# Rework of the opening phase (adaLN column sums, activation splits, first weight unit), of how the second half's Strassen operands are kept in DRAM, and of prefetch timing around the output projection

A Trainium2 kernel in Tile, reviewed for correctness before it was run.

## The reference

~~~python
import jax, jax.numpy as jnp
from jax import lax
import numpy as np
D_MODEL = 2048
BATCH = 1
SEQ = 1024
DEPTH = 1
GRID_W = 64
CTX_LEN = 256
N_MIXERS = 2
N_HEADS = 16
HEAD_DIM = D_MODEL // N_HEADS
NA_MAX_ROWS = 8
NA_COLS = 16
CONV_WIDTH = 3
N_EXPERTS = 16
EC_FACTOR = 2
D_FF_EXPERT = D_MODEL // 2
N_MOD = 6
RMS_EPS = 1e-6
NEG_INF = -1e30
N_CONV_LAYERS = (DEPTH + N_MIXERS - 1) // N_MIXERS
N_NA_LAYERS = DEPTH // N_MIXERS
kernel_name = "hybrid_shortconv_natten_ecmoe_dit"
def rmsnorm(x, g):
    xf = x.astype(jnp.float32)
    y = xf * lax.rsqrt(jnp.mean(xf * xf, axis=-1, keepdims=True) + RMS_EPS)
    return (y * g.astype(jnp.float32)).astype(x.dtype)
def modulate(h, shift, scale):
    return h * (1 + scale[:, None]) + shift[:, None]
def depthwise_conv(u, w):
    pad = CONV_WIDTH // 2
    return lax.conv_general_dilated(u, w[:, None, :], (1,), [(pad, pad)],
                                    dimension_numbers=('NWC', 'WIO', 'NWC'),
                                    feature_group_count=u.shape[-1])
def short_conv_mixer(h, w_in, w_conv, w_out):
    b_gate, c_gate, u = jnp.split(h @ w_in, 3, axis=-1)
    return (b_gate * depthwise_conv(c_gate * u, w_conv)) @ w_out
def project_heads(h, w):
    B, N, _ = h.shape
    n = w.shape[-1] // D_MODEL
    return (h @ w).reshape(B, N, n, N_HEADS, HEAD_DIM)
def context_self_attention(q, k, v):
    s = jnp.einsum('bqhd,bkhd->bhqk', q, k).astype(jnp.float32) * (HEAD_DIM ** -0.5)
    p = jax.nn.softmax(s, axis=-1).astype(v.dtype)
    return jnp.einsum('bhqk,bkhd->bqhd', p, v)
def neighbourhood_attention(q, k, v, k_ctx, v_ctx, rpb):
    B, S, H, Dh = q.shape
    rows = S // GRID_W
    kh = min(NA_MAX_ROWS, rows)
    kw = NA_COLS
    n_loc = kh * GRID_W
    scale = Dh ** -0.5
    q_rows = q.reshape(B, rows, GRID_W, H, Dh).transpose(1, 0, 2, 3, 4)
    kg = k.reshape(B, rows, GRID_W, H, Dh)
    vg = v.reshape(B, rows, GRID_W, H, Dh)
    col = jnp.arange(GRID_W)
    col_start = jnp.clip(col - kw // 2, 0, GRID_W - kw)
    col_in = (col[None, :] >= col_start[:, None]) & (col[None, :] < col_start[:, None] + kw)
    col_mask = jnp.broadcast_to(col_in[:, None, :], (GRID_W, kh, GRID_W)).reshape(GRID_W, n_loc)
    dc_idx = jnp.clip(col[None, :] - col[:, None] + NA_COLS - 1, 0, 2 * NA_COLS - 2)
    row_ids = jnp.arange(rows)
    row_start = jnp.clip(row_ids - kh // 2, 0, rows - kh)
    def one_row(args):
        q_r, r, s0 = args
        k_blk = lax.dynamic_slice_in_dim(kg, s0, kh, axis=1).reshape(B, n_loc, H, Dh)
        v_blk = lax.dynamic_slice_in_dim(vg, s0, kh, axis=1).reshape(B, n_loc, H, Dh)
        dr_idx = s0 + jnp.arange(kh) - r + NA_MAX_ROWS - 1
        bias = rpb[:, dr_idx][:, :, dc_idx]
        bias = bias.transpose(0, 2, 1, 3).reshape(H, GRID_W, n_loc).astype(jnp.float32)
        s_loc = jnp.einsum('bqhd,bkhd->bhqk', q_r, k_blk).astype(jnp.float32) * scale + bias
        s_loc = jnp.where(col_mask, s_loc, NEG_INF)
        s_ctx = jnp.einsum('bqhd,bkhd->bhqk', q_r, k_ctx).astype(jnp.float32) * scale
        p = jax.nn.softmax(jnp.concatenate([s_loc, s_ctx], axis=-1), axis=-1).astype(v.dtype)
        return (jnp.einsum('bhqk,bkhd->bqhd', p[..., :n_loc], v_blk)
                + jnp.einsum('bhqk,bkhd->bqhd', p[..., n_loc:], v_ctx))
    out = lax.map(one_row, (q_rows, row_ids, row_start))
    return out.transpose(1, 0, 2, 3, 4).reshape(B, S, H * Dh)
def expert_choice_moe(h, w_router, w1, w3, w2):
    B, N, D = h.shape
    cap = max(1, EC_FACTOR * N // N_EXPERTS)
    aff = jax.nn.softmax((h @ w_router).astype(jnp.float32), axis=-1)
    g, idx = lax.top_k(aff.transpose(0, 2, 1), cap)
    xe = jax.vmap(lambda hb, ib: hb[ib])(h, idx)
    a = jnp.einsum('becd,edf->becf', xe, w1)
    u = jnp.einsum('becd,edf->becf', xe, w3)
    y = jnp.einsum('becf,efd->becd', jax.nn.silu(a) * u, w2) * g[..., None].astype(h.dtype)
    bidx = jnp.arange(B)[:, None, None]
    return jnp.zeros_like(h).at[bidx, idx].add(y)
def setup_inputs(seed: int = 0) -> dict:
    key = jax.random.key(seed)
    ks = jax.random.split(key, 20)
    D, F, E = D_MODEL, D_FF_EXPERT, N_EXPERTS
    nrm = jax.random.normal
    return {
        'x': nrm(ks[0], (BATCH, SEQ, D), jnp.float32),
        'c': nrm(ks[1], (BATCH, D), jnp.float32),
        'ctx': nrm(ks[2], (BATCH, CTX_LEN, D), jnp.float32),
        'c_ctx': nrm(ks[3], (D,), jnp.float32),
        'w_ada': nrm(ks[4], (DEPTH, D, N_MOD * D), jnp.float32) * (0.5 * D ** -0.5),
        'b_ada': nrm(ks[5], (DEPTH, N_MOD * D), jnp.float32) * 0.01,
        'norm_g': 1.0 + 0.02 * nrm(ks[6], (DEPTH, 2, D), jnp.float32),
        'conv_w_in': nrm(ks[7], (N_CONV_LAYERS, D, 3 * D), jnp.float32) * D ** -0.5,
        'conv_w': nrm(ks[8], (N_CONV_LAYERS, CONV_WIDTH, D), jnp.float32) * CONV_WIDTH ** -0.5,
        'conv_w_out': nrm(ks[9], (N_CONV_LAYERS, D, D), jnp.float32) * D ** -0.5,
        'attn_w_qkv': nrm(ks[10], (N_NA_LAYERS, D, 3 * D), jnp.float32) * D ** -0.5,
        'attn_w_out': nrm(ks[11], (N_NA_LAYERS, D, D), jnp.float32) * D ** -0.5,
        'attn_rpb': 0.1 * nrm(ks[12], (N_NA_LAYERS, N_HEADS, 2 * NA_MAX_ROWS - 1, 2 * NA_COLS - 1), jnp.float32),
        'w_router': nrm(ks[13], (DEPTH, D, E), jnp.float32) * D ** -0.5,
        'w1': nrm(ks[14], (DEPTH, E, D, F), jnp.float32) * D ** -0.5,
        'w3': nrm(ks[15], (DEPTH, E, D, F), jnp.float32) * D ** -0.5,
        'w2': nrm(ks[16], (DEPTH, E, F, D), jnp.float32) * F ** -0.5,
        'final_g': 1.0 + 0.02 * nrm(ks[17], (D,), jnp.float32),
    }
def reference(x, c, ctx, c_ctx, w_ada, b_ada, norm_g, conv_w_in, conv_w, conv_w_out,
              attn_w_qkv, attn_w_out, attn_rpb, w_router, w1, w3, w2, final_g):
    B, S, D = x.shape
    Nc = ctx.shape[1]
    silu_c = jax.nn.silu(c)
    silu_cc = jax.nn.silu(c_ctx)[None]
    for i in range(DEPTH):
        last = i == DEPTH - 1
        j = i // N_MIXERS
        sh1, sc1, g1, sh2, sc2, g2 = jnp.split(silu_c @ w_ada[i] + b_ada[i], N_MOD, axis=-1)
        csh1, csc1, cg1, csh2, csc2, cg2 = jnp.split(silu_cc @ w_ada[i] + b_ada[i], N_MOD, axis=-1)
        hx = modulate(rmsnorm(x, norm_g[i, 0]), sh1, sc1)
        hc = modulate(rmsnorm(ctx, norm_g[i, 0]), csh1, csc1)
        if i % N_MIXERS == 0:
            yx = short_conv_mixer(hx, conv_w_in[j], conv_w[j], conv_w_out[j])
            yc = None if last else short_conv_mixer(hc, conv_w_in[j], conv_w[j], conv_w_out[j])
        else:
            qkv_x = project_heads(hx, attn_w_qkv[j])
            if last:
                kv_c = project_heads(hc, attn_w_qkv[j][:, D_MODEL:])
                k_c, v_c = kv_c[:, :, 0], kv_c[:, :, 1]
                yc = None
            else:
                qkv_c = project_heads(hc, attn_w_qkv[j])
                q_c, k_c, v_c = qkv_c[:, :, 0], qkv_c[:, :, 1], qkv_c[:, :, 2]
                yc = context_self_attention(q_c, k_c, v_c).reshape(B, Nc, D) @ attn_w_out[j]
            yx = neighbourhood_attention(qkv_x[:, :, 0], qkv_x[:, :, 1], qkv_x[:, :, 2],
                                         k_c, v_c, attn_rpb[j]) @ attn_w_out[j]
        x = x + g1[:, None] * yx
        x = x + g2[:, None] * expert_choice_moe(modulate(rmsnorm(x, norm_g[i, 1]), sh2, sc2),
                                               w_router[i], w1[i], w3[i], w2[i])
        if not last:
            ctx = ctx + cg1[:, None] * yc
            ctx = ctx + cg2[:, None] * expert_choice_moe(modulate(rmsnorm(ctx, norm_g[i, 1]), csh2, csc2),
                                                         w_router[i], w1[i], w3[i], w2[i])
    return rmsnorm(x, final_g)
_drawn_inputs = setup_inputs
def setup_inputs(seed=0):
    import zlib
    import numpy as np
    out = dict(_drawn_inputs(seed))
    spreads = {}
    factors = {'b_ada': 3.645, 'norm_g': 3.933, 'final_g': 2.823}
    for name, (base, spread) in spreads.items():
        noise = np.random.default_rng([zlib.crc32(name.encode()), seed]).standard_normal(out[name].shape)
        drawn = base * np.exp(spread * noise) if base else spread * noise
        out[name] = __import__('jax').numpy.asarray(drawn.astype(out[name].dtype))
    for name, factor in factors.items():
        out[name] = (out[name] * factor).astype(out[name].dtype)
    return out
~~~

## The kernel before

This version passed the check below.

Parts that the change does not touch are left out, as marked.

~~~python
from contextlib import ExitStack
import concourse.bass as bass
import concourse.tile as tile
from concourse import mybir
from concourse._compat import with_exitstack
F32 = mybir.dt.float32
F32R = mybir.dt.float32r
BF16 = mybir.dt.bfloat16
I32 = mybir.dt.int32
AF = mybir.ActivationFunctionType
OP = mybir.AluOpType
AX = mybir.AxisListType
P = 128
N = 1024
D = 2048
E = 16
F = 1024
CAP = 128
NC_ = N // P
KD = D // P
KF = F // P
EPS = 1e-6
TAGS = {"s": 28, "p": 7, "w": 4, "c": 4, "a": 6}
NQ = 4
# ... lines 25 to 27 left out
def hybrid_layer(ctx: ExitStack, tc: tile.TileContext, x, c, w_ada, b_ada, norm_g, w_in, w_conv, w_out,
# ... lines 29 to 32 left out
    consts = ctx.enter_context(tc.tile_pool(name="consts", bufs=1))
    slots = ctx.enter_context(tc.tile_pool(name="slots", bufs=4))
    scratch = ctx.enter_context(tc.tile_pool(name="scratch", bufs=1, space=bass.MemoryType.DRAM))
    psum = ctx.enter_context(tc.tile_pool(name="psum", bufs=2, space=bass.MemoryType.PSUM))
    ctx.enter_context(tc.manual_schedule())
    def slot(dtype=F32, name="s", tag="s"):
        return slots.tile([P, 1024], dtype, name=name, tag=tag, bufs=TAGS[tag])
    def own(tag, dtype=F32, name=None):
        return slot(dtype, name or tag, {"y": "c", "xg": "w"}[tag])
    part_n = [None]
    def part(name):
        if part_n[0] is None:
            return slot(F32R, name, "p")
        part_n[0] = (part_n[0] + 1) % 9
        return slot(F32R, name, "p" if part_n[0] < 7 else "a")
    def acc_bank():
        return psum.tile([P, 512], F32, name="acc", tag="acc", bufs=6)
    def tr_bank():
        return psum.tile([P, 512], F32, name="tr", tag="tr", bufs=2)
    mm = nc.tensor.matmul
    def v3(t, b=128):
        return t.rearrange("p (a b) -> p a b", b=b)
    def split(raw, hi=None, lo=None):
        hi = part("hi") if hi is None else hi
        lo = part("lo") if lo is None else lo
        nc.scalar.copy(hi, raw)
        nc.vector.tensor_sub(lo, raw, hi.bitcast(F32))
        return hi, lo
    def rsqrt(y, v):
        nc.gpsimd.tensor_tensor(y, v, mhalf.to_broadcast([P, v.shape[1]]), op=OP.pow)
    ident = consts.tile([P, P], F32, name="ident")
    iot = consts.tile([P, P], F32, name="iot")
    nc.gpsimd.iota(iot, pattern=[[1, P]], base=0, channel_multiplier=-1, allow_small_or_imprecise_dtypes=True)
    nc.vector.tensor_scalar(ident, iot, 0.0, None, op0=OP.is_equal)
    before = consts.tile([P, P], BF16, name="before")
    nc.vector.tensor_scalar(before, iot, 0.0, None, op0=OP.is_gt)
    ones_b = consts.tile([P, P], BF16, name="ones_b")
    nc.vector.memset(ones_b, 1.0)
    ones = consts.tile([P, 1], F32, name="ones")
    nc.vector.memset(ones, 1.0)
    ones_row = consts.tile([1, P], F32, name="ones_row")
    nc.vector.memset(ones_row, 1.0)
    mhalf = consts.tile([P, 1], F32, name="mhalf")
    nc.vector.memset(mhalf, -0.5)
    slot_ids = iot
    nc.gpsimd.iota(slot_ids, pattern=[[1, P]], base=0, channel_multiplier=0, allow_small_or_imprecise_dtypes=True)
    work = ctx.enter_context(ExitStack())
    wp = work.enter_context(tc.tile_pool(name="work", bufs=2))
# ... lines 81 to 85 left out
    wr = consts.tile([P, KD, E], F32, name="wr")
    nc.scalar.dma_start(wr, dram(w_router, 0, [E, P], [P * E, KD], [1, E]))
    cols = consts.tile([P, P], F32, name="cols")
    silu_c = consts.tile([P, KD], F32, name="silu_c")
    ng1, ng2 = cols[:, 16:32], cols[:, 32:48]
    ba1 = cols[:, 96:112]
    ba2 = cols[:, 112:128]
    def wc(i, j):
        return cols[:, 48 + 16 * i + j:49 + 16 * i + j]
    rows2 = slot(name="rows2", tag="w")[:16, :P]
    nc.scalar.dma_start(rows2, dram(final_g, 0, [P, 16], [1, P]))
    fgc = consts.tile([P, KD], F32, name="fgc")
    def columns():
        ps = tr_bank()
        nc.tensor.transpose(ps[:, :P], rows, ident)
        nc.vector.tensor_copy(cols, ps[:, :P])
        nc.scalar.activation(silu_c, cols[:, 0:16], AF.Silu)
        nc.vector.tensor_scalar(cols[:, 112:128], cols[:, 112:128], 1.0, None, op0=OP.add)
        ps = tr_bank()
        nc.tensor.transpose(ps[:, :16], rows2, ident[:16, :16])
        nc.vector.tensor_copy(fgc, ps[:, :16])
    g2c = consts.tile([P, KD], F32, name="g2c")
    def spread(dst, col, b):
        ps = tr_bank()
        for i in range(4):
            nc.tensor.transpose(ps[:, i * P:(i + 1) * P], col[:, 4 * b + i:4 * b + i + 1].to_broadcast([P, P]), ident)
        nc.scalar.copy(dst, ps)
    G1 = consts.tile([P, KD], F32, name="G1")
    S1 = consts.tile([P, KD], F32, name="S1")
    G2 = consts.tile([P, KD], F32, name="G2")
    S2 = consts.tile([P, KD], F32, name="S2")
    wa_raw = {}
    def wa_load(i, tag):
        g, r = divmod(i, 8)
        t = slot(name="wa", tag=tag) if isinstance(tag, str) else tag
        if g < 8:
            for a in range(2):
                nc.sync.dma_start(t[:, a * 512:(a + 1) * 512].rearrange("p (m b) -> p m b", m=2),
                                  dram(w_ada, (2 * r + a) * P * 6 * D + g * 256, [6 * D, P], [D, 2], [1, 256]))
        else:
            m, q = divmod(g, 4)
            col = m * D + q * 512
            if r == 0:
                a = wp.tile([P, 512], F32, name="ada_acc") if g < 20 else slot(name="ada_acc")[:, :512]
                nc.gpsimd.memset(a, 0.0)
                nc.gpsimd.dma_start(a[0:1], dram(b_ada, col, [512, 1], [1, 512]))
                wa_acc[g] = a
            nc.sync.dma_start(v3(t, 512), dram(w_ada, r * 2 * P * 6 * D + col, [6 * D, P], [P * 6 * D, 2], [1, 512]))
        wa_raw[i] = t
    wa_acc, wa_ps = {}, {}
    def wa_part(i, a, on_pe=()):
        g, r = divmod(i, 8)
        if r == 0 and a == 0 and g < 8:
            wa_acc[g] = wp.tile([P, 512], F32, name="ada_acc")
            if on_pe:
                wa_ps[g] = tr_bank()
        acc = wa_acc[g]
        t = v3(wa_raw[i], 512)
        k = 2 * r + a
        if k in on_pe:
            mm(wa_ps[g][0:1], silu_c[:, k:k + 1], t[:, a], start=k == on_pe[0], stop=k == on_pe[-1])
        elif k == 0 and g < 8:
            nc.vector.tensor_scalar(acc, t[:, a], silu_c[:, k:k + 1], None, op0=OP.mult)
        else:
            nc.vector.scalar_tensor_tensor(acc, t[:, a], silu_c[:, k:k + 1], acc, op0=OP.mult, op1=OP.add)
        if a == 1:
            wa_raw.pop(i)
# ... lines 153 to 155 left out
    mods = scratch.tile([1, D], F32, name="mods")
    def wa_sum(g):
        acc = wa_acc.pop(g)
        m, q = divmod(g, 4)
        if m == 2:
# ... lines 161 to 163 left out
            nc.scalar.copy(row, ps[0:1])
            nc.gpsimd.dma_start(mods[:, q * 512:(q + 1) * 512], row)
            return
        row = wa_ps.pop(g, None)
        if row is not None:
            r_sb = slot(name="wa_row", tag="w")[0:1, :512]
            nc.scalar.copy(r_sb, row[0:1])
        ps = tr_bank()
        for b in range(4):
            c = slice(b * P, (b + 1) * P)
            mm(ps[:, b:b + 1], acc[:, c], ones, start=b == 0, stop=row is None, skip_group_check=True)
            if row is not None:
                mm(ps[:, b:b + 1], r_sb[:, c], ones[0:1], start=False, stop=True, skip_group_check=True)
        if g < 8:
            d2 = slice(2 * g, 2 * g + 2)
            nc.vector.tensor_add(S1[:, d2], ps[:, 0:2], ba1[:, d2])
            nc.vector.tensor_add(G1[:, d2], ps[:, 2:4], ba2[:, d2])
            nc.vector.tensor_mul(G1[:, d2], G1[:, d2], ng1[:, d2])
            return
        s = slice(4 * q, 4 * q + 4)
        if m == 4:
            nc.vector.scalar_tensor_tensor(G2[:, s], ps[:, :4], 1.0, ng2[:, s], op0=OP.add, op1=OP.mult)
        else:
            nc.vector.tensor_copy((S2 if m == 3 else g2c)[:, s], ps[:, :4])
    wa_n = [32, 32]
    wa_bufs, sums = [], []
    def wa_ahead(n, upto):
        while wa_n[0] < min(wa_n[1] + n, upto):
            i = wa_n[0]
            if i % 8 == 0 and len(wa_acc) > 1 and sums:
                wa_sum(sums.pop(0)[0])
            wa_load(i, "a" if i < 112 else "s" if i >= 160 else wa_bufs[i % len(wa_bufs)])
            wa_n[0] += 1
    def wa_half(i, a, ahead, upto):
        wa_part(i, a)
        if a:
# ... lines 200 to 202 left out
            wa_ahead(ahead, upto)
    def sum_step():
        for e in sums:
            e[1] -= 1
        if sums and sums[0][1] <= 0:
            wa_sum(sums.pop(0)[0])
    def wa_next(upto, ahead):
        sum_step()
        i = wa_n[1]
        if i < upto:
# ... lines 213 to 216 left out
    for c_ in range(NC_):
        xrow.append([slot(name="xrow") for _ in range(2)])
        for hf in range(2):
            nc.sync.dma_start(xrow[c_][hf], x[c_ * P:(c_ + 1) * P, hf * 1024:(hf + 1) * 1024])
    LA1 = 8
    for i in range(LA1):
        wa_load(i, "s")
    ss = consts.tile([P, NC_, 4], F32, name="ss")
    xT = {}
    xs = scratch.tile([8, P, N], F32, name="xs")
    rb = slot(name="rb", tag="a")
    def x_stats(c_):
# ... lines 229 to 232 left out
        nc.vector.tensor_add(v, ss[:, c_, 0:1], ss[:, c_, 1:2])
        nc.vector.tensor_scalar(v, v, 1.0 / D, EPS, op0=OP.mult, op1=OP.add)
        rsqrt(ss[:, c_, 3:4], v)
    def x_spread(c_):
# ... lines 237 to 245 left out
    def xt_at(c_, q):
        if c_ % 2 == 0:
            xT[q, c_ // 2] = slot(name="xT", tag=("c", "a", "p", "p")[q])
        return v3(xT[q, c_ // 2], 256)[:, :, (c_ % 2) * P:(c_ % 2 + 1) * P]
    def x_first(c_, pss):
        for q in range(2):
            nc.vector.tensor_tensor(xt_at(c_, q), v3(pss[q]),
                                    rb[:, None, c_ * P:(c_ + 1) * P].to_broadcast([P, 4, P]), op=OP.mult)
    def x_second(c_):
        for q in (2, 3):
            t = xt_at(c_, q)
            ps = x_transpose(c_, q)
            if q == 2:
                nc.scalar.copy(t, v3(ps))
            else:
                nc.vector.tensor_copy(t, v3(ps))
            if c_ % 2:
                nc.gpsimd.dma_start(xs[4 * q - 8:4 * q - 4, :, (c_ - 1) * P:(c_ + 1) * P].rearrange("k p t -> p k t"),
                                    v3(xT.pop((q, c_ // 2)), 256))
    x_stats(0)
    columns()
# ... lines 267 to 275 left out
    S = {}
    def cols_of(j):
        return S1[:, j:j + 1], G1[:, j:j + 1]
    def h_start(j):
        out_ = []
        for k in (2 * j, 2 * j + 1):
            b, g = cols_of(k)
            t = slot(name="hT", tag="s" if j < 2 else "c")
            for i in range(4):
                nc.scalar.activation(t[:, i * 256:(i + 1) * 256], v3(xT[k // 4, i], 256)[:, k % 4], AF.Identity,
                                     bias=b, scale=g)
            out_.append(t)
        if j % 2:
            for i in range(4):
                xT.pop((j // 2, i))
        return out_
    KEYS = {1: 0, 2: 1, 4: 2, 3: 3, 5: 4, 6: 5, 7: 6}
    sd = scratch.tile([4, 14, P, 512], F32, name="sd")
    def sd_at(j, k0, part, k1=None):
        a = 2 * KEYS[k0] + part
        b = a + 1 if k1 is None else 2 * KEYS[k1] + part
        return dram(sd, ((j - 4) * 14 + a) * P * 512, [512, P], [(b - a) * P * 512, 2], [1, 512])
    def job(j):
        L, H = slice(0, 512), slice(512, 1024)
        tt = []
        def load():
            for k in (2 * j, 2 * j + 1):
                t = slot(name="hT", tag="a")
                nc.sync.dma_start(t, xs[k - 8])
                tt.append(t)
        def scale(i):
            nc.vector.tensor_mul(tt[i], tt[i], rb)
        def modulate():
            for k, t in zip((2 * j, 2 * j + 1), tt):
                b, g = cols_of(k)
                nc.scalar.activation(t, t, AF.Identity, bias=b, scale=g)
            t = slot(F32R, "sa", "a")
            nc.scalar.copy(t[:, L], tt[0][:, L])
            nc.vector.tensor_sub(t[:, H], tt[0][:, L], t[:, L].bitcast(F32))
            nc.gpsimd.dma_start(sd_at(j, 1, 0), v3(t.bitcast(F32), 512))
        def both(i, k0, k1):
            hi, lo = split(tt[i], slot(F32R, "sh", "a"), slot(F32R, "sl", "a"))
            for part, t in enumerate((hi, lo)):
                nc.gpsimd.dma_start(sd_at(j, k0, part, k1), v3(t.bitcast(F32), 512))
        def op(o, d, a, b):
            (di, ds), (ai, as_), (bi, bs) = d, a, b
            nc.vector.tensor_tensor(tt[di][:, ds], tt[ai][:, as_], tt[bi][:, bs], op=o)
        eL, eH, oL, oH = (0, L), (0, H), (1, L), (1, H)
        return load, [(1.3, lambda: scale(0)), (1.3, lambda: scale(1)), (0.7, modulate), (1.3, lambda: both(1, 2, 4)),
                      (0.7, lambda: op(OP.add, oH, eH, oH)), (0.7, lambda: op(OP.subtract, eH, eL, eH)),
                      (0.7, lambda: op(OP.subtract, eL, oH, eL)), (0.7, lambda: op(OP.subtract, oL, oL, eL)),
                      (1.3, lambda: both(0, 6, 7)), (1.3, lambda: (both(1, 3, 5), tt.clear()))]
    def s_load(j, k0, k1, tag="s"):
        q = j % NQ
        if k1 is None:
            t = slot(F32R, "sa", tag)
            nc.sync.dma_start(v3(t.bitcast(F32), 512), sd_at(j, k0, 0))
            return {(k0, q): (t[:, :512], t[:, 512:])}
        hl = []
        for part in range(2):
            t = slot(F32R, "sh", tag)
            nc.sync.dma_start(v3(t.bitcast(F32), 512), sd_at(j, k0, part, k1))
            hl.append(t)
        return {(k0, q): tuple(t[:, :512] for t in hl), (k1, q): tuple(t[:, 512:] for t in hl)}
    def s_steps(j, tt, tag):
        ev, od = tt
        q = j % NQ
        L, H = slice(0, 512), slice(512, 1024)
        raw, tl = {}, {}
        def two(name):
            tl[name] = slot(F32R, "sh"), slot(F32R, "sl")
            return tl[name]
        def a11():
# ... lines 349 to 351 left out
            S[1, q] = t[:, L], t[:, H]
        def half(name, src, i, keys):
            if i == 0:
                two(name)
            hi, lo = tl[name]
            s = H if i else L
            nc.scalar.copy(hi[:, s], src[:, s])
            nc.vector.tensor_sub(lo[:, s], src[:, s], hi[:, s].bitcast(F32))
            S[keys[i], q] = hi[:, s], lo[:, s]
        def s12(i):
            if i == 0:
                raw[0] = slot(name="sr", tag=tag)
                nc.vector.tensor_add(raw[0][:, L], ev[:, H], od[:, H])
            else:
                nc.vector.tensor_sub(raw[0][:, H], raw[0][:, L], ev[:, L])
            half("12", raw[0], i, (5, 6))
        def s34(i):
            if i == 0:
                raw[1] = slot(name="sr", tag=tag)
                nc.vector.tensor_sub(raw[1][:, L], ev[:, L], ev[:, H])
            else:
                nc.vector.tensor_sub(raw[1][:, H], od[:, L], raw[0][:, H])
            half("34", raw[1], i, (7, 3))
        return [a11, lambda: s12(0), lambda: s12(1), lambda: half("o", od, 0, (2, 4)), lambda: s34(0),
                lambda: s34(1), lambda: half("o", od, 1, (2, 4))]
    ORDER = (1, 5, 6, 2, 7, 3, 4)
    ORDER2 = (1, 5, 6, 7, 3, 2, 4)
    NU = 24
    units = [(ph, jp, pt) for ph in range(2) for jp in range(8) for pt in range(3)]
    win, parts = {}, {}
    def w_load(u):
        if u >= len(units):
            return
# ... lines 385 to 387 left out
        for kh in range(2):
            t = slot(name="win", tag="w")
            nc.sync.dma_start(v3(t, 256), dram(w_in, (8 * ph + kh) * P * 3 * D + col,
                                               [3 * D, P], [2 * P * 3 * D, NQ], [1, 256]))
            win[u].append(t)
    def views(u):
# ... lines 394 to 407 left out
    def make_lo(u, p):
        hi, lo = parts[u, p]
        nc.vector.tensor_sub(v3(lo), source(u, p), v3(hi).bitcast(F32))
        if p == 4:
            win.pop(u)
    def produce(u, s):
        for f in (make_sum, make_hi, make_lo):
            f(u, ORDER[s])
# ... lines 416 to 425 left out
    part_sums = scratch.tile([NU, 2, P, N], F32, name="psums")
    zd = scratch.tile([KD, P, N], F32, name="zd")
# ... lines 428 to 457 left out
    L, H = slice(0, 512), slice(512, 1024)
    def steady(u, beside):
# ... lines 460 to 463 left out
        for s, p in enumerate(order):
# ... lines 465 to 467 left out
            bk = banks[b]
            product(u, p, bk, range(NQ), p in (1, 5, 2))
            if p == 1:
                c1, c2 = out_tiles(u)
# ... lines 472 to 474 left out
            else:
                if (u, 4) in lo_todo:
                    make_lo(u, 4)
                if u + 2 < len(units):
                    w_load(u + 2)
            if more:
                make_sum(u + 1, nxt[s])
# ... lines 482 to 488 left out
            if more:
                make_hi(u + 1, nxt[s])
                if s == 6:
                    lo_todo.add((u + 1, 4))
            if p == 3:
                unit_done(u, 1, c2)
        unit_done(u, 0, c1)
    lo_todo = set()
    wide_bank = {}
    def wide_pair(u, q, prods=ORDER):
        for p in prods:
            if q == 0:
                wide_bank[p] = tr_bank() if p == ORDER[-1] else acc_bank()
            product(u, p, wide_bank[p], (q,), q == 0)
    def wide_done(u):
        c1, c2 = out_tiles(u)
        bk = wide_bank
        add = nc.vector.tensor_add
        nc.scalar.copy(c1[:, L], bk[1])
        rest = [lambda: add(c2[:, L], bk[6], c1[:, L]), lambda: add(c1[:, H], bk[7], c2[:, L]),
                lambda: add(c1[:, L], bk[2], c1[:, L]), lambda: add(c2[:, H], bk[5], c1[:, H]),
                lambda: add(c2[:, L], bk[5], c2[:, L]), lambda: add(c2[:, L], bk[3], c2[:, L]),
                lambda: add(c1[:, H], bk[4], c1[:, H])]
        make_hi(u + 1, ORDER[0])
        for s, f in enumerate(rest):
            make_lo(u + 1, ORDER[s])
            if s < 6:
                make_sum(u + 1, ORDER[s + 1])
                make_hi(u + 1, ORDER[s + 1])
            f()
        bk.clear()
        unit_done(u, 0, c1)
        unit_done(u, 1, c2)
    ON_PE = (3, 5, 7, 8, 9, 11, 12, 13, 14, 15)
    ON_PE0 = (1, 3, 5, 7, 9, 11, 13, 15)
    todo_s = []
    made = [0]
    def ada_go(g):
        for r in range(8):
            wa_step(8 * g + r, ON_PE if g else ON_PE0)
            if 8 * g + r + LA1 < 32:
                wa_load(8 * g + r + LA1, "s")
            if g == 0 and r == 0:
                w_load(0)
            if todo_s:
                todo_s.pop(0)()
            if g == 1:
                produce(0, r) if r < 7 else w_load(1)
            elif g == 0:
                x_second(r)
        wa_sum(g)
        while todo_s:
            todo_s.pop(0)()
    for g in range(5):
        if g < 4:
            ada_go(g)
        else:
            while todo_s:
                todo_s.pop(0)()
        if g:
            wide_pair(0, g - 1)
        if g < 4:
            todo_s = s_steps(g, h_start(g), "s" if g < 2 else "c")
    xrow.clear()
    wide_done(0)
    w_load(2)
    todo, credit = [], [0.0]
    def background(us):
        credit[0] = min(credit[0] + us, 2.6)
        while todo and todo[0][0] <= credit[0]:
            cost, f = todo.pop(0)
            credit[0] -= cost
            f()
    def wa_todo(i0, i1, ahead):
        todo.append((0, lambda: wa_ahead(ahead, i1)))
# ... lines 564 to 570 left out
    for j in range(4, 8):
        load, steps = job(j)
        todo.insert(len(todo) - 8, (0, load))
        todo.extend(steps)
        wa_todo(at[j - 4], at[j - 3], 3)
    FREE = (2.0, 1.3, 1.3, 1.3, 0.7, 1.3, 1.3)
    def first_half(u, s):
        sum_step()
        background(FREE[s] * 0.86)
    for u in range(1, NU - 1):
        steady(u, first_half)
    while todo:
        todo.pop(0)[1]()
    while sums:
        sum_step()
    early = {}
    def change(u, s):
        p = ORDER[s]
        if p == 1:
            for j in (4, 5):
                early.update(s_load(j, 2, 4, "a"))
        for p_, k0, k1 in ((1, 1, None), (6, 5, 6), (3, 3, 7), (4, 2, 4)):
            if p == p_:
                for q in range(NQ):
                    S.pop((k0, q))
                    S.pop((k1, q), None)
                for j in range(4, 8):
                    if p != 4 or j > 5:
                        S.update(s_load(j, k0, k1))
        if p == 4:
            S.update(early)
            early.clear()
    steady(NU - 1, change)
    wa_bufs += [slot(name="wa"), slot(name="wa"), slot(name="wa", tag="a")]
    bt += [slot(name="bt") for _ in range(2)]
    wa_todo(112, 160, 3)
    def second_half(u, s):
        ph, jp, pt = units[u]
        sum_step()
        if pt == 2:
            for f in {2: [(gate, 1)], 3: [(gate, 0)], 5: [(tap, 1, 0)], 6: [(tap, 1, 1)]}.get(s, ()):
                f[0](jp, *f[1:])
        elif pt == 0 and jp:
            for f in {0: [(tap, 0, 0), (tap, 0, 1)], 3: [(emit, 1)], 5: [(emit, 0)]}.get(s, ()):
                f[0](jp - 1, *f[1:])
        if pt == 1 or pt == 0 and s not in (0, 3, 5):
            background(FREE[s] * 0.86)
    for u in range(NU, 2 * NU - 2):
        steady(u, second_half)
    PARTS = ((0, 3), (3, 3), (6, 2))
    wo_seq = [(pt, q, kp) for pt in range(3) for q in range(4) for kp in range(8)]
    wraw, wo, zraw, zhl, xq_t = {}, {}, {}, {}, {}
    wo_n = [0, 0]
    def wo_load():
        i = wo_n[0]
        if i >= len(wo_seq):
            return
        pt, q, kp = wo_seq[i]
        t = slot(name="woraw", tag="s" if i < 4 else "a")
        nc.sync.dma_start(v3(t, 512), dram(w_out, 2 * kp * P * D + q * 512, [D, P], [P * D, 2], [1, 512]))
        wraw[i] = t
        wo_n[0] += 1
    def wo_split():
        i = wo_n[1]
        if i >= len(wo_seq):
            return
        wo[wo_seq[i]] = split(wraw.pop(i))
        wo_n[1] += 1
    def zk(pt):
        return 1024 // (PARTS[pt][1] * P)
    def z_load(pt, i):
        c0, n = PARTS[pt]
        t = slot(name="zraw")[:, :zk(pt) * n * P]
        nc.sync.dma_start(v3(t, n * P), zd[i * zk(pt):(i + 1) * zk(pt), :, c0 * P:(c0 + n) * P]
                          .rearrange("k p t -> p k t"))
        zraw[pt, i] = t
    def z_split(pt, i):
        raw = zraw.pop((pt, i))
        w = zk(pt) * PARTS[pt][1] * P
        if pt == 0 and i == 0:
            hi, lo = own("xg", F32R, "hi"), own("xg", F32R, "lo")
        else:
            hi, lo = slot(F32R, "hi"), slot(F32R, "lo")
        zhl[pt, i] = split(raw, hi[:, :w], lo[:, :w])
    def x_load(pt, q):
        c0, n = PARTS[pt]
        xq_t[pt, q] = []
        for i in range(0, n, 2):
            m = min(2, n - i)
            t = slot(name="xq")[:, :m * 512]
            nc.sync.dma_start(v3(t, 512), dram(x, (c0 + i) * P * D + q * 512, [D, P], [P * D, m], [1, 512]))
            xq_t[pt, q].append(t)
    early_z = {1: [lambda: z_load(0, 0)], 2: [wo_load], 3: [wo_load], 5: [lambda: z_split(0, 0)]}
    def before_last(u, s):
        second_half(u, s)
        for f in early_z.get(s, ()):
            f()
    steady(2 * NU - 2, before_last)
    while todo:
        todo.pop(0)[1]()
    pre = {0: [lambda: z_load(0, 1)], 2: [lambda: z_load(0, 2), lambda: z_load(0, 3)],
           3: [lambda: z_split(0, 1)], 4: [wo_split], 5: [lambda: z_load(0, 4), lambda: z_load(0, 5)],
           6: [lambda: z_split(0, 2), wo_load]}
    def last_unit(u, s):
        sum_step()
        for f in {3: [(gate, 1)], 4: [(gate, 0)], 5: [(tap, 1, 0), (tap, 1, 1)], 6: [(tap, 0, 0), (tap, 0, 1)]}.get(s, ()):
            f[0](7, *f[1:])
        for f in pre.get(s, ()):
            f()
    steady(2 * NU - 1, last_unit)
    while sums:
        sum_step()
    part_n[0] = 0
    z_load(0, 6)
    z_split(0, 3)
    wo_split()
    emit(7, 1)
    z_split(0, 4)
    emit(7, 0)
    wa_bufs.clear()
    bt.clear()
    S.clear()
    wo_load()
    z_split(0, 5)
    x_load(0, 0)
    z_split(0, 6)
    z_load(0, 7)
    work.close()
    mp = ctx.enter_context(tc.tile_pool(name="moe", bufs=2))
    p2 = ctx.enter_context(ExitStack())
    rbias = consts.tile([P, E], F32, name="rbias")
    rbias_row = consts.tile([1, E], F32, name="rbias_row")
    ps = tr_bank()
    for k in range(KD):
        mm(ps[:1, :E], S2[:, k:k + 1], wr[:, k], start=k == 0, stop=k == KD - 1)
    nc.vector.tensor_copy(rbias_row, ps[:1, :E])
    wrp = wr
    nc.vector.tensor_tensor(wrp, wr, G2[:, :, None].to_broadcast([P, KD, E]), op=OP.mult)
    def spread_bias():
        ps = tr_bank()
# ... lines 711 to 713 left out
    for i in range(2):
        nc.gpsimd.dma_start(g1b[i], mods[:, i * 1024:(i + 1) * 1024].to_broadcast([P, 1024]))
    x1d = [scratch.tile([N, 1024], F32, name=f"x1d{i}") for i in range(2)]
    accd = [scratch.tile([N, 1024], F32, name=f"accd{i}") for i in range(2)]
    def out_mm(bank, pt, i, q, k):
        kz, n = zk(pt), PARTS[pt][1]
        zh, zl = zhl[pt, k // kz]
        wh, wl = wo[pt, q, k // 2]
        zs = slice((k % kz) * n * P + i * P, (k % kz) * n * P + (i + 1) * P)
        ws = slice((k % 2) * 512, (k % 2 + 1) * 512)
        mm(bank, zh[:, zs], wh[:, ws], start=k == 0, stop=False)
        mm(bank, zh[:, zs], wl[:, ws], start=False, stop=False)
        mm(bank, zl[:, zs], wh[:, ws], start=False, stop=k == KD - 1)
    ss2 = consts.tile([P, NC_, 4], F32, name="ss2")
    r2 = consts.tile([P, NC_], F32, name="r2")
    aff = consts.tile([P, NC_, E], F32, name="aff")
    lg = consts.tile([P, 3, E], F32, name="lg")
    sm = consts.tile([P, 4, 4], F32, name="sm")
# ... lines 732 to 746 left out
    def x1_store(pt, q):
        c0, n = PARTS[pt]
        for dst in (x1d, accd):
            for i in range(0, n, 2):
                m = min(2, n - i)
                r0 = (c0 + i) * P
                nc.gpsimd.dma_start(dst[q // 2][r0:r0 + m * P, (q % 2) * 512:(q % 2 + 1) * 512]
                                    .rearrange("(c p) d -> p c d", p=P),
                                    v3(xq_t[pt, q][i // 2], 512))
    def out_transpose(ch, q):
        xq = xblock(ch, q)
# ... lines 758 to 778 left out
    warm = consts.tile([P, 1], F32, name="warm")
    def rms2(pt):
        c0, n = PARTS[pt]
        v = sm[:, 0, :n]
# ... lines 783 to 785 left out
        nc.scalar.activation(warm, ones, AF.Exp)
    def softmax(pt):
        c0, n = PARTS[pt]
        r = r2[:, c0:c0 + n, None].to_broadcast([P, n, E])
# ... lines 790 to 801 left out
    def top_rounds(pt):
        c0, n = PARTS[pt]
        w = (n + (pt > 0)) * P
        def start():
            cand = mp.tile([E, 512], F32, name="cand", bufs=1)
            best[pt] = mp.tile([E, P], F32, name="best")
# ... lines 808 to 825 left out
    h2 = {}
    def out_part(pt, hooks):
        c0, n = PARTS[pt]
        kz = zk(pt)
# ... lines 830 to 889 left out
    NAT = (1, 5)
# ... lines 891 to 902 left out
    def c_load(tag="s"):
# ... lines 904 to 907 left out
        t = slot(name="craw", tag=tag)
        nc.sync.dma_start(t, dram(src, off, [stride, P], [1, 1024]))
        craw[i] = t
        nload[0] += 1
    def c_split():
        i = nsplit[0]
        if i >= len(chunks):
            return
        if not is_nat(i):
            chl[i] = split(craw.pop(i))
        nsplit[0] += 1
    rows_e, rank_ps, rank_n = {}, {}, {}
    def rank_rows(e, c0, c1):
        if c0 == 0:
            rows_e[e] = slot(name="arow")
        for b in range(c0 // 4, (c1 + 3) // 4):
            lo, hi = max(c0, 4 * b), min(c1, 4 * b + 4)
            ps = tr_bank()
            for ch in range(lo, hi):
                nc.tensor.transpose(ps[:, (ch - 4 * b) * P:(ch - 4 * b + 1) * P],
                                    aff[:, ch, e:e + 1].to_broadcast([P, P]), ident)
            nc.scalar.copy(rows_e[e][:, lo * P:hi * P], ps[:, (lo - 4 * b) * P:(hi - 4 * b) * P])
    def rank_part(e, src, t0, t1):
        if e not in rank_ps:
            rank_ps[e] = acc_bank()
            rank_n[e] = 0
        ps, row = rank_ps[e], rows_e[e]
        a = aff[:, src, e:e + 1]
        g = slots.tile([P, 2048], BF16, name="cmp", tag="s", bufs=TAGS["s"])
# ... lines 937 to 942 left out
        if own:
            nc.vector.scalar_tensor_tensor(g[:, N:N + P], row[:, src * P:(src + 1) * P], a, before,
                                           op0=OP.is_equal, op1=OP.mult)
        todo_mm = [(t, g[:, t * P:(t + 1) * P]) for t in range(t0, t1)]
        if own:
# ... lines 948 to 953 left out
    rank_todo = []
    def rank_flush():
        while rank_todo:
            rank_todo.pop(0)()
    K0, K1, K, SL = 5, 18, 22, 3
    K2, NR0 = 8, 3
    KG, KH = 12, 13
    def prefetch(n, limit):
        for _ in range(n):
            if nload[0] < limit:
                c_load()
    hooks = {(0, 5): [spread_bias]}
    for q in range(4):
        for k in range(1, 16, 2):
            hooks.setdefault((q, k), []).append(lambda: wa_next(192, 2))
    out_part(0, hooks)
    hooks = {(0, 0): [sum_step], (0, 1): [lambda: rms2(0)], (0, 12): [lambda: softmax(0)]}
    for q in range(3):
        hooks.setdefault((q, 13), []).append(lambda: prefetch(2, K0))
    for i, f in enumerate(top_rounds(0)):
        hooks.setdefault((1 + i // 8, 2 * (i % 8)), []).append(f)
    out_part(1, hooks)
    hooks = {(0, 1): [lambda: rms2(1)], (0, 12): [lambda: softmax(1)], (1, 0): [lambda: rank_rows(0, 0, 6)]}
    for c_ in range(6):
        hooks.setdefault((1, 2 * c_ + 2), []).append(lambda c_=c_: rank_part(0, c_, 0, 6))
        hooks.setdefault((1, 2 * c_ + 4), []).insert(0, rank_flush)
    for i, f in enumerate(top_rounds(1)):
        hooks.setdefault((2 + i // 9, 1 + i % 9), []).append(f)
    for q in range(4):
        for k in range(1, 16, 2):
            hooks.setdefault((q, k), []).append(lambda q=q, k=k: prefetch(1 if k % 4 == 3 else q // 3,
                                                                         K1 + max(0, 2 * (4 * q + k // 4 - 12))))
    aux = slot(F32R, "aux", "a")[:, :NC_ * E * 6].rearrange("p (c e m) -> p c e m", c=NC_, e=E)
    tok = consts.tile([P, NC_], F32, name="tok")
    nc.gpsimd.iota(tok, pattern=[[P, NC_]], base=0, channel_multiplier=1, allow_small_or_imprecise_dtypes=True)
    for i in (0, 5):
        nc.gpsimd.tensor_copy(aux[:, :, :, i], tok[:, :, None].to_broadcast([P, NC_, E]))
    def aux_put(i, v):
        nc.gpsimd.tensor_copy(aux[:, :, :, i], v)
        nc.gpsimd.tensor_tensor(aux[:, :, :, i + 1], v, aux[:, :, :, i].bitcast(F32), op=OP.subtract)
    out_part(2, hooks)
    rms2(2)
    while log_todo:
        out_logits(*log_todo.pop(0))
    softmax(2)
    aux_put(3, r2[:, :, None].to_broadcast([P, NC_, E]))
    aux_put(1, aff)
    while nload[0] < K1 + K2:
        c_load()
    thrb = consts.tile([P, E], F32, name="thrb")
    ge = consts.tile([P, 2, NC_, E], BF16, name="ge")
    need = consts.tile([P, E], F32, name="need")
    sel = consts.tile([P, NC_, E], F32, name="sel")
    pos_all = consts.tile([P, NC_, E], F32, name="pos_all")
# ... lines 1008 to 1014 left out
    def place_2():
        pt = tr_bank()
        for k in range(NC_):
            mm(pt[:, :E], ones_b, ge[:, 0, k], start=k == 0, stop=k == NC_ - 1)
        nc.vector.tensor_scalar(need, pt[:, :E], -1.0, float(CAP), op0=OP.mult, op1=OP.add)
        pf = tr_bank()
        pf4 = pf[:, :2 * NC_ * E].rearrange("p (m c e) -> p m c e", m=2, c=NC_)
# ... lines 1022 to 1030 left out
        nc.vector.tensor_add(pos_all, pf4[:, 0], pos_all)
        nc.vector.scalar_tensor_tensor(pos_all, pos_all, 1.0, sel, op0=OP.add, op1=OP.mult)
        nc.vector.tensor_scalar(pos_all, pos_all, -1.0, None, op0=OP.add)
    info, xg, oh_t = {}, {}, {}
    def select(e):
# ... lines 1036 to 1047 left out
        inf = mp.tile([P, 4], F32, name="inf", bufs=4)
        idx = mp.tile([P, 1], I32, name="idx", bufs=4)
# ... lines 1050 to 1068 left out
    def xe_part(e, b, quick=False):
# ... lines 1070 to 1098 left out
        split(t[:, s], hi[:, s], lo[:, s])
    def use_chunk(i, banks, sf, sh, sl, first, last):
        if is_nat(i):
            w = craw.pop(i)
# ... lines 1103 to 1131 left out
    def next_chunk():
# ... lines 1133 to 1139 left out
        return i
    def seg_up(e, hooks):
        ab = [acc_bank() for _ in range(2)]
        ub = [acc_bank() for _ in range(2)]
# ... lines 1144 to 1151 left out
        gate_up(e, ab, ub)
    def seg_down(e, hooks, emit):
        hh, hl = hT2[e]
        for hf in range(2):
# ... lines 1156 to 1163 left out
    def y_evac(e, hf, yb):
# ... lines 1165 to 1168 left out
        return y
    def down_scatter(e, hooks):
        def emit(hf, yb):
            y = y_evac(e, hf, yb)
# ... lines 1173 to 1226 left out
    L = E - 1
# ... lines 1228 to 1247 left out
    sf = consts.tile([P, NC_, 8], F32, name="sf")
# ... lines 1249 to 1325 left out
_INS = ["x", "c", "w_ada", "b_ada", "norm_g", "conv_w_in", "conv_w", "conv_w_out", "w_router", "w1", "w3", "w2",
        "final_g"]
def kernel(**inputs):
# ... lines 1329 to 1333 left out
    for name in _INS:
        a = np.ascontiguousarray(inputs[name])
        arrays[name] = a
        args.append(nc.dram_tensor(name, a.shape, mybir.dt.from_np(a.dtype), kind="ExternalInput").ap())
    o = nc.dram_tensor("out", (1, N, D), F32, kind="ExternalOutput").ap()
# ... lines 1339 to 1343 left out
~~~

## The change

The change takes work off VectorE and off the critical path. The shift and scale columns are finished on ScalarE as one affine each, using a precomputed `bg1`. In the opening phase the splitting of modulated activations is put two groups behind the adaLN sums, so that `x_second` spreads over two groups. For the second half, operands 7 and 3 are stored once as raw fp32 in `sr` and split on reload, which saves DMA traffic and background work. Some z, w_out and adaLN loads are also moved to other times.

~~~diff
--- before.py
+++ after.py
@@ -94,14 +94,15 @@
         return cols[:, 48 + 16 * i + j:49 + 16 * i + j]
     rows2 = slot(name="rows2", tag="w")[:16, :P]
     nc.scalar.dma_start(rows2, dram(final_g, 0, [P, 16], [1, P]))
     fgc = consts.tile([P, KD], F32, name="fgc")
+    bg1 = consts.tile([P, KD], F32, name="bg1")
     def columns():
         ps = tr_bank()
         nc.tensor.transpose(ps[:, :P], rows, ident)
         nc.vector.tensor_copy(cols, ps[:, :P])
         nc.scalar.activation(silu_c, cols[:, 0:16], AF.Silu)
-        nc.vector.tensor_scalar(cols[:, 112:128], cols[:, 112:128], 1.0, None, op0=OP.add)
+        nc.vector.scalar_tensor_tensor(bg1, ba2, 1.0, ng1, op0=OP.add, op1=OP.mult)
         ps = tr_bank()
         nc.tensor.transpose(ps[:, :16], rows2, ident[:16, :16])
         nc.vector.tensor_copy(fgc, ps[:, :16])
     g2c = consts.tile([P, KD], F32, name="g2c")
@@ -174,12 +175,12 @@
             mm(ps[:, b:b + 1], acc[:, c], ones, start=b == 0, stop=row is None, skip_group_check=True)
             if row is not None:
                 mm(ps[:, b:b + 1], r_sb[:, c], ones[0:1], start=False, stop=True, skip_group_check=True)
         if g < 8:
-            d2 = slice(2 * g, 2 * g + 2)
-            nc.vector.tensor_add(S1[:, d2], ps[:, 0:2], ba1[:, d2])
-            nc.vector.tensor_add(G1[:, d2], ps[:, 2:4], ba2[:, d2])
-            nc.vector.tensor_mul(G1[:, d2], G1[:, d2], ng1[:, d2])
+            for i in range(2):
+                d = slice(2 * g + i, 2 * g + i + 1)
+                nc.scalar.activation(S1[:, d], ps[:, i:i + 1], AF.Identity, bias=ba1[:, d])
+                nc.scalar.activation(G1[:, d], ps[:, 2 + i:3 + i], AF.Identity, bias=bg1[:, d], scale=ng1[:, d])
             return
         s = slice(4 * q, 4 * q + 4)
         if m == 4:
             nc.vector.scalar_tensor_tensor(G2[:, s], ps[:, :4], 1.0, ng2[:, s], op0=OP.add, op1=OP.mult)
@@ -289,8 +290,9 @@
             for i in range(4):
                 xT.pop((j // 2, i))
         return out_
     KEYS = {1: 0, 2: 1, 4: 2, 3: 3, 5: 4, 6: 5, 7: 6}
+    sr = scratch.tile([4, P, 1024], F32, name="sr")
     sd = scratch.tile([4, 14, P, 512], F32, name="sd")
     def sd_at(j, k0, part, k1=None):
         a = 2 * KEYS[k0] + part
         b = a + 1 if k1 is None else 2 * KEYS[k1] + part
@@ -316,16 +318,28 @@
         def both(i, k0, k1):
             hi, lo = split(tt[i], slot(F32R, "sh", "a"), slot(F32R, "sl", "a"))
             for part, t in enumerate((hi, lo)):
                 nc.gpsimd.dma_start(sd_at(j, k0, part, k1), v3(t.bitcast(F32), 512))
+        hl = []
+        def half(i, s, o):
+            if not hl:
+                hl.extend((slot(F32R, "sh", "a"), slot(F32R, "sl", "a")))
+            split(tt[i][:, s], hl[0][:, o], hl[1][:, o])
+        def done():
+            half(0, L, H)
+            for part, t in enumerate(hl):
+                nc.gpsimd.dma_start(sd_at(j, 5, part, 6), v3(t.bitcast(F32), 512))
+            nc.gpsimd.dma_start(sr[j - 4, :, :512], tt[0][:, H])
+            nc.gpsimd.dma_start(sr[j - 4, :, 512:], tt[1][:, L])
         def op(o, d, a, b):
             (di, ds), (ai, as_), (bi, bs) = d, a, b
             nc.vector.tensor_tensor(tt[di][:, ds], tt[ai][:, as_], tt[bi][:, bs], op=o)
         eL, eH, oL, oH = (0, L), (0, H), (1, L), (1, H)
         return load, [(1.3, lambda: scale(0)), (1.3, lambda: scale(1)), (0.7, modulate), (1.3, lambda: both(1, 2, 4)),
-                      (0.7, lambda: op(OP.add, oH, eH, oH)), (0.7, lambda: op(OP.subtract, eH, eL, eH)),
+                      (0.7, lambda: op(OP.add, oH, eH, oH)), (0.7, lambda: half(1, H, L)),
+                      (0.7, lambda: op(OP.subtract, eH, eL, eH)),
                       (0.7, lambda: op(OP.subtract, eL, oH, eL)), (0.7, lambda: op(OP.subtract, oL, oL, eL)),
-                      (1.3, lambda: both(0, 6, 7)), (1.3, lambda: (both(1, 3, 5), tt.clear()))]
+                      (0.7, done)]
     def s_load(j, k0, k1, tag="s"):
         q = j % NQ
         if k1 is None:
             t = slot(F32R, "sa", tag)
@@ -529,27 +543,33 @@
             if 8 * g + r + LA1 < 32:
                 wa_load(8 * g + r + LA1, "s")
             if g == 0 and r == 0:
                 w_load(0)
+            if g < 2 and r % 2 == 0:
+                x_second(4 * g + r // 2)
+            if g == 1 and r % 2:
+                produce(0, r // 2)
             if todo_s:
                 todo_s.pop(0)()
-            if g == 1:
-                produce(0, r) if r < 7 else w_load(1)
-            elif g == 0:
-                x_second(r)
         wa_sum(g)
-        while todo_s:
-            todo_s.pop(0)()
-    for g in range(5):
-        if g < 4:
-            ada_go(g)
-        else:
-            while todo_s:
-                todo_s.pop(0)()
-        if g:
-            wide_pair(0, g - 1)
-        if g < 4:
-            todo_s = s_steps(g, h_start(g), "s" if g < 2 else "c")
+    def left(g):
+        return s_steps(g, hT_of.pop(g), "s" if g < 2 else "c")
+    hT_of = {}
+    for g in range(4):
+        if g > 1:
+            todo_s = left(g - 2)
+        ada_go(g)
+        if g == 1:
+            for s in range(4, 7):
+                produce(0, s)
+            w_load(1)
+        if g > 1:
+            wide_pair(0, g - 2)
+        hT_of[g] = h_start(g)
+    for g in (2, 3):
+        for f in left(g):
+            f()
+        wide_pair(0, g)
     xrow.clear()
     wide_done(0)
     w_load(2)
     todo, credit = [], [0.0]
@@ -582,39 +602,55 @@
     while todo:
         todo.pop(0)[1]()
     while sums:
         sum_step()
-    early = {}
+    early, raw34 = {}, {}
     def change(u, s):
         p = ORDER[s]
         if p == 1:
             for j in (4, 5):
                 early.update(s_load(j, 2, 4, "a"))
-        for p_, k0, k1 in ((1, 1, None), (6, 5, 6), (3, 3, 7), (4, 2, 4)):
+        for p_, k0, k1 in ((1, 1, None), (6, 5, 6), (4, 2, 4)):
             if p == p_:
                 for q in range(NQ):
                     S.pop((k0, q))
                     S.pop((k1, q), None)
                 for j in range(4, 8):
                     if p != 4 or j > 5:
                         S.update(s_load(j, k0, k1))
+        if p == 3:
+            for j in (4, 5):
+                raw_load(j)
         if p == 4:
             S.update(early)
             early.clear()
+    def raw_load(j):
+        t = slot(name="sraw", tag="a")
+        nc.sync.dma_start(t, sr[j - 4])
+        raw34[j] = t
+    def raw_split(j):
+        hi, lo = split(raw34.pop(j), slot(F32R, "sh"), slot(F32R, "sl"))
+        S[7, j % NQ] = hi[:, L], lo[:, L]
+        S[3, j % NQ] = hi[:, H], lo[:, H]
+        if j < 6:
+            raw_load(j + 2)
     steady(NU - 1, change)
     wa_bufs += [slot(name="wa"), slot(name="wa"), slot(name="wa", tag="a")]
     bt += [slot(name="bt") for _ in range(2)]
     wa_todo(112, 160, 3)
     def second_half(u, s):
         ph, jp, pt = units[u]
+        if u == NU and s < 2:
+            raw_split(2 * s + 4)
+            raw_split(2 * s + 5)
         sum_step()
         if pt == 2:
             for f in {2: [(gate, 1)], 3: [(gate, 0)], 5: [(tap, 1, 0)], 6: [(tap, 1, 1)]}.get(s, ()):
                 f[0](jp, *f[1:])
         elif pt == 0 and jp:
             for f in {0: [(tap, 0, 0), (tap, 0, 1)], 3: [(emit, 1)], 5: [(emit, 0)]}.get(s, ()):
                 f[0](jp - 1, *f[1:])
-        if pt == 1 or pt == 0 and s not in (0, 3, 5):
+        if u > NU and (pt == 1 or pt == 0 and s not in (0, 3, 5)):
             background(FREE[s] * 0.86)
     for u in range(NU, 2 * NU - 2):
         steady(u, second_half)
     PARTS = ((0, 3), (3, 3), (6, 2))
@@ -637,12 +673,12 @@
         wo[wo_seq[i]] = split(wraw.pop(i))
         wo_n[1] += 1
     def zk(pt):
         return 1024 // (PARTS[pt][1] * P)
-    def z_load(pt, i):
+    def z_load(pt, i, eng=nc.sync):
         c0, n = PARTS[pt]
         t = slot(name="zraw")[:, :zk(pt) * n * P]
-        nc.sync.dma_start(v3(t, n * P), zd[i * zk(pt):(i + 1) * zk(pt), :, c0 * P:(c0 + n) * P]
+        eng.dma_start(v3(t, n * P), zd[i * zk(pt):(i + 1) * zk(pt), :, c0 * P:(c0 + n) * P]
                           .rearrange("k p t -> p k t"))
         zraw[pt, i] = t
     def z_split(pt, i):
         raw = zraw.pop((pt, i))
@@ -686,16 +722,20 @@
     wo_split()
     emit(7, 1)
     z_split(0, 4)
     emit(7, 0)
+    z_load(0, 7, nc.gpsimd)
     wa_bufs.clear()
     bt.clear()
     S.clear()
     wo_load()
+    wo_load()
     z_split(0, 5)
+    wo_split()
     x_load(0, 0)
     z_split(0, 6)
-    z_load(0, 7)
+    for _ in range(2):
+        wo_load()
     work.close()
     mp = ctx.enter_context(tc.tile_pool(name="moe", bufs=2))
     p2 = ctx.enter_context(ExitStack())
     rbias = consts.tile([P, E], F32, name="rbias")
@@ -962,15 +1002,18 @@
         for _ in range(n):
             if nload[0] < limit:
                 c_load()
     hooks = {(0, 5): [spread_bias]}
-    for q in range(4):
+    for q in range(1, 4):
         for k in range(1, 16, 2):
             hooks.setdefault((q, k), []).append(lambda: wa_next(192, 2))
     out_part(0, hooks)
-    hooks = {(0, 0): [sum_step], (0, 1): [lambda: rms2(0)], (0, 12): [lambda: softmax(0)]}
+    hooks = {(0, 1): [lambda: rms2(0)], (0, 12): [lambda: softmax(0)]}
     for q in range(3):
         hooks.setdefault((q, 13), []).append(lambda: prefetch(2, K0))
+    for k in range(1, 16, 2):
+        hooks.setdefault((0, k), []).append(lambda: wa_next(192, 2))
+    hooks.setdefault((1, 1), []).append(sum_step)
     for i, f in enumerate(top_rounds(0)):
         hooks.setdefault((1 + i // 8, 2 * (i % 8)), []).append(f)
     out_part(1, hooks)
     hooks = {(0, 1): [lambda: rms2(1)], (0, 12): [lambda: softmax(1)], (1, 0): [lambda: rank_rows(0, 0, 6)]}
~~~

## The check

The check is the build for the chip, then a run in the instruction-level simulator with its race detector on. The run must end, and the outputs must be finite and agree with the reference within bounds. The ways it can end:

A. it passes
B. a data race: two accesses to the same memory (SBUF, PSUM or DRAM) that nothing orders, a PSUM bank conflict among them
C. a semaphore race: a wait that different increments can meet, or an increment or clear that is not ordered with a wait and can change what the wait sees
D. deadlock or hang: instructions wait on each other for ever, whether the build finds the cycle, the simulator stops, or the run times out
E. NaN or inf turns up in an output or on the way
F. wrong values: finite, but they differ from the reference by more than the check allows
G. a read of memory that was never written or still holds another tile's data, or an access out of bounds
H. the build refuses the kernel: no space, an operand or instruction that the hardware rules do not allow, or a check of the builder such as low-precision accumulation
I. the chip stops the program with an error

## The review, before the run

**Slots of tag "c" in the opening loop (least trusted).** `TAGS` gives "c" four slots, and the change leaves that line alone. Three users matter here:
- `xT` with q = 0 takes four tiles. Their last reads are in `h_start(1)`, so they are gone before group 2.
- `h_start(j)` takes two tiles through `tag="s" if j < 2 else "c"`, so groups 2 and 3 take two "c" tiles each.
- `s_steps` takes two `sr` tiles under the tag passed in, which `left` sets with `"s" if g < 2 else "c"`.

In the old order, `s_steps(2)` ran inside `ada_go(3)`, before `h_start(3)`. The peak was 2 hT + 2 sr = 4, an exact fit. Then hT and sr of group 2 died and group 3 did the same.

In the new order, `hT_of[2] = h_start(2)` and `hT_of[3] = h_start(3)` both run inside the first loop. Only afterwards does `for g in (2, 3): for f in left(g): f()` start. On entry to `left(2)`, all four "c" slots hold hT tiles.

`s12(0)` of group 2 then does `raw[0] = slot(name="sr", tag=tag)` with tag "c" and writes it by `tensor_add(raw[0][:, L], ev[:, H], od[:, H])`. This is a fifth live tile, and none of the four can leave:
- hT of group 2 is read by this very instruction, and again in `s12(1)` and `s34`.
- hT of group 3 is read only in `left(3)`, whose own `sr` tiles come later in the same tag.

First writes within a tag keep code order, so `sr` cannot overtake the hT writes of group 3. The slot it waits for is released only by work that itself waits on `sr`. With both `sr` tiles the need is six against four. This is a cycle over slots, found at build time.

**Tag "s" in the same phase.** The tightest early point is 16 xrow + 8 wa = 24 of 28. In group 2 it is about 8 wa + 4 hT + 2 sr + 7 S = 21. The end needs 28 for S alone. This fits.

**Tags "p" and "w".** In group 1 two `xT` tiles share "p" with the growing unit 0 parts. The stores that free `xT` come earlier in the code, so seven is enough. `win[0]` (2) plus `wa_row` (1) fit "w", and `w_load(1)` follows `produce(0, 6)`, which drops `win[0]`.

**Data dependences of the delay.** `h_start` reads q = 0 and 1, written by `x_first`, so moving `x_second` is safe. `wide_pair(0, g)` always follows `left(g)`. `wide_pair(0, 0)` follows all seven `produce` calls.

**ScalarE affine.** `ng1*ps + (ba2+1)*ng1` equals the old `(ps + ba2 + 1)*ng1`. Scale and bias are [P,1] pointer operands, and the Trainium skill page "ScalarE: Activation LUTs" gives exactly `func(scale * in + bias)`. Safe.

**Raw operands through `sr`.** `half(1, H, L)` captures key 5 right after the add. `half(0, L, H)` captures key 6. `tt[0][:, H]` is key 7 and `tt[1][:, L]` is key 3, matching `raw_split`. The DRAM writes precede the reads through tracked tiles.

**Tag "a" at the half change.** Four `early` tiles plus two `sraw` make six. The reloads for j = 6 and 7 reuse released tiles, and the `wa` buffer in "a" is first written after unit NU, since background is gated by `u > NU`. S[7] and S[3] are ready at s = 1, before products 7 and 3. Fits.

**z, w_out and hook moves.** The loads keep tracked dependences. Issuing one on gpsimd needs no cast. The `wa_next` calls move in time but keep their number: 24 + 8 = 32. Extra w_out splits draw on "p"/"a" parts; partly hidden, a smaller doubt.

Chances: A 5%, B 2%, C 1%, D 84%, E 1%, F 2%, G 1%, H 4%, I 0%.
Forecast: D.

## The result

The version deadlocked.

~~~text
DeadlockException: Deadlock detected!
Tile win_1004 (needed by I-1005, InstDMACopy from kernel.py::404) is waiting for a slot of tag 'w' of pool 'slots' (bufs=4); all of that tag's slots are held by win_625, win_627, win_985, win_987.
Tile sr_855 (needed by I-856, InstTensorTensor from kernel.py::378) is waiting for a slot of tag 'c' of pool 'slots' (bufs=4); all of that tag's slots are held by hT_751, hT_756, hT_842, hT_847.
If the tiles on a line above must be live at the same time, raise bufs= for their tag or give some of them another tag.
  line 1382, in kernel: with tile.TileContext(nc) as tc:
~~~

## The repair

A later version passed the same check. Against the failing version:

~~~diff
--- before.py
+++ after.py
@@ -546,19 +546,19 @@
                 w_load(0)
             if g < 2 and r % 2 == 0:
                 x_second(4 * g + r // 2)
             if g == 1 and r % 2:
                 produce(0, r // 2)
             if todo_s:
                 todo_s.pop(0)()
         wa_sum(g)
     def left(g):
-        return s_steps(g, hT_of.pop(g), "s" if g < 2 else "c")
+        return s_steps(g, hT_of.pop(g), "s" if g < 2 else "a")
     hT_of = {}
     for g in range(4):
         if g > 1:
             todo_s = left(g - 2)
         ada_go(g)
         if g == 1:
             for s in range(4, 7):
                 produce(0, s)
             w_load(1)
@@ -653,22 +653,22 @@
             background(FREE[s] * 0.86)
     for u in range(NU, 2 * NU - 2):
         steady(u, second_half)
     PARTS = ((0, 3), (3, 3), (6, 2))
     wo_seq = [(pt, q, kp) for pt in range(3) for q in range(4) for kp in range(8)]
     wraw, wo, zraw, zhl, xq_t = {}, {}, {}, {}, {}
     wo_n = [0, 0]
     def wo_load():
         i = wo_n[0]
-        if i >= len(wo_seq):
+        if i >= len(wo_seq) or i >= 8 and i - wo_n[1] > 2:
             return
         pt, q, kp = wo_seq[i]
-        t = slot(name="woraw", tag="s" if i < 4 else "a")
+        t = slot(name="woraw", tag="s" if i < 8 else "a")
         nc.sync.dma_start(v3(t, 512), dram(w_out, 2 * kp * P * D + q * 512, [D, P], [P * D, 2], [1, 512]))
         wraw[i] = t
         wo_n[0] += 1
     def wo_split():
         i = wo_n[1]
         if i >= len(wo_seq):
             return
         wo[wo_seq[i]] = split(wraw.pop(i))
         wo_n[1] += 1
@@ -727,20 +727,19 @@
     wa_bufs.clear()
     bt.clear()
     S.clear()
     wo_load()
     wo_load()
     z_split(0, 5)
     wo_split()
     x_load(0, 0)
     z_split(0, 6)
-    for _ in range(2):
-        wo_load()
+    wo_load()
     work.close()
     mp = ctx.enter_context(tc.tile_pool(name="moe", bufs=2))
     p2 = ctx.enter_context(ExitStack())
     rbias = consts.tile([P, E], F32, name="rbias")
     rbias_row = consts.tile([1, E], F32, name="rbias_row")
     ps = tr_bank()
     for k in range(KD):
         mm(ps[:1, :E], S2[:, k:k + 1], wr[:, k], start=k == 0, stop=k == KD - 1)
     nc.vector.tensor_copy(rbias_row, ps[:1, :E])
~~~

## Which parts matter

Each of these was run through the same check:

- only the part of the repair at lines 555 to 555 (from `return s_steps(g, hT_of.pop(g), "s" if g < 2 else "c")`) of the failing version: deadlocked ("DeadlockException: Deadlock detected! / Tile lo_7985 (needed by I-7987, InstTensorTensor from kernel.py::59) is waiting for a slot of tag 'a' of pool 'slots' (bufs=6); all of that tag's slots are held by hi_7984, woraw_7890, woraw_7908, woraw_7910, woraw_7958, woraw_7982. / If the tiles on a line above must be live at the same time, raise bufs= for their tag or give some of them another tag.")
- only the part of the repair at lines 662 to 665 (from `if i >= len(wo_seq):`) of the failing version: deadlocked, as before
- only the part of the repair at lines 736 to 737 (from `for _ in range(2):`) of the failing version: deadlocked, as before
- the repair without its part at lines 555 to 555 (from `return s_steps(g, hT_of.pop(g), "s" if g < 2 else "c")`) of the failing version: deadlocked, as before
- the repair without its part at lines 662 to 665 (from `if i >= len(wo_seq):`) of the failing version: deadlocked ("DeadlockException: Deadlock detected! / Tile lo_10239 (needed by I-10241, InstTensorTensor from kernel.py::59) is waiting for a slot of tag 'a' of pool 'slots' (bufs=6); all of that tag's slots are held by aux_10227, hi_10238, woraw_10122, woraw_10150, woraw_10180, woraw_10236. / If the tiles on a line above must be live at the same time, raise bufs= for their tag or give some of them another tag.")
- the repair without its part at lines 736 to 737 (from `for _ in range(2):`) of the failing version: passed the check

## Why

There are two separate slot deadlocks in this version. The printed message shows the first, and the second appears once the first is cured.

**Tag "c" (4 slots).** `left` ends in `"s" if g < 2 else "c"`, while the new loops changed when it runs. In code order:
1. `h_start(2)`, at the end of trip g = 2, writes two hT tiles with tag "c".
2. `h_start(3)`, at the end of trip g = 3, writes two more.
3. Only then does `for g in (2, 3)` run `left(2)`. Its step `s12(0)` allocates `raw[0] = slot(name="sr", tag=tag)` and writes it with `nc.vector.tensor_add(raw[0][:, L], ev[:, H], od[:, H])`.

The four hT tiles come first and the sr tile comes later and waits for one of them. Group 2's tiles are read by that same add and by later steps. Group 3's tiles are read only in `left(3)`, later still. The demand is five at once against four slots, so nothing can leave.

The message fits: sr_855 waits for hT_751, hT_756, hT_842 and hT_847. Since no sr is among the holders, this is group 2's first sr tile; by `s34` a `raw[0]` would be held too. It is the slot tile, not the DRAM tensor also named `sr`. Before the change, group 2's steps ran in `ada_go(3)`, ahead of `h_start(3)`, so the peak was 2 hT + 2 sr = 4.

The tag "w" line is best read as a consequence. By allocation order, win_625 and win_627 belong to unit 1, win_985 and win_987 to unit 2, and win_1004 to unit 3. All of unit 2's and unit 3's tiles are numbered after sr_855, and unit 1's tiles are freed by calls in `wide_done(0)`, which also come after it. No tag "w" line was changed by the repair.

**Tag "a" (6 slots).** The count of w_out loads ahead of splits grew. Before `out_part(0)` the old code made 4 loads and 2 splits, a lead of 2. The changed code makes 2 + 1 + 2 + 2 = 7 loads and 3 splits, a lead of 4, and from i = 4 the raw tiles use tag "a".

`part` puts two of every nine parts in "a", and these can be the hi and lo of one split. In the run with line 555 alone, five woraw and hi_7984 come first. The later `lo` waits on them, but its own raw tile cannot be released before the subtraction that writes `lo`, and hi is also held for the matmuls of `out_mm` that read it. The other raws are read by later splits.

Without lines 662 to 665 the lead is 6 − 3 = 3, and four woraw, hi and `aux` fill the six. A lead of 2 gives 3 raw + hi + lo + aux = 6, an exact fit. The step counts of five and four fit one load before each split; the body of `out_part` is left out, so that order is inferred.

**Repair.** Line 555 moves group 2 and 3's sr to "a", where `xT` q = 1 has been released by `h_start(3)` and `rb` is the main resident. The demand on "c" falls to four hT, which is a cure. Lines 662 to 665 cap the raws: `i >= 8 and i - wo_n[1] > 2` lets a load from i = 8 on bring the count to three at most, and the first eight go to "s". Both are needed: each one left out deadlocks. Lines 736 to 737 are not needed, since the repair without them passed. The guard and the tag limit `i < 8` were not run apart; by the counts, the guard bounds the lead.

The ScalarE affine, raw DRAM operands, `bg1` and hook moves stay in the passing version and have no part in this.

## On a chip

The program is refused while it is built, so nothing reaches a chip. The slot counts in the code ask for five live tiles in four slots, so in this order the want of slots is real and not a fussy rule.

## The review in hindsight

The forecast was right, and the deciding step was to compare the order of `h_start(3)` and `left(2)` in the new loops against the order in the old one, then count tag "c": four hT on entry, and the sr tile as "a fifth live tile". That matches the message's waiter and holders.

The real flaw is in the paragraph on z, w_out and hook moves: "Extra w_out splits draw on "p"/"a" parts; partly hidden, a smaller doubt." It named a doubt but did not count the loads against the splits. The printed lines alone give 7 `wo_load` calls against 3 `wo_split` calls, where the old version had 4 against 2. They also show that raw tiles from i = 4 use "a" and that two parts of nine go there. A lead of 4 instead of 2 was therefore visible; only the point in `out_part` where it runs out of slots is hidden. This is a second deadlock, as the run with line 555 alone shows.

The review's finding that "w" fits in the opening phase stands as far as the runs show: the message's "w" line is best read as code behind the sr tile that cannot proceed, and the message of the run with line 555 alone has no "w" line.

## What to carry to other kernels

When work is put off by a trip or a group, recount every tag its tiles use: a tile that was freed before the next trip may now overlap that trip's tiles. A fit that was exact, here 4 of 4 in "c" and, by the counts, 6 of 6 in "a", has no room for one more.
For a prefetch, subtract splits from loads before and after the change, and add the temporary tiles of the same tag that one step needs at once.
When the first deadlock is cured, look for another: here the cure of "c" alone exposed the one in "a".
